# A change to a kernel

A Trainium2 kernel in Tile. Each change is traced through the code before it is run; then its result is given, and at the end why.

## The inputs

From the reference program:

~~~python
D_MODEL = 1024
BATCH = 1
SEQ = 512
DEPTH = 1
GRID_W = 64
N_HEADS = 8
HEAD_DIM = 64
ATTN_WIDTH = N_HEADS * HEAD_DIM
CONV_WIDTH = D_MODEL // 2
CONV_K = 3
WIN_ROWS_MAX = 8
WIN_COLS = 16
Q_COL_BLOCK = 16
KEY_COL_SPAN = 32
D_FF = 4 * D_MODEL
EPS = 1e-6
NEG_INF = -1e30
PROJ_SPLITS = [ATTN_WIDTH, ATTN_WIDTH, ATTN_WIDTH, CONV_WIDTH, CONV_WIDTH, CONV_WIDTH, D_MODEL]
PROJ_WIDTH = 3 * ATTN_WIDTH + 3 * CONV_WIDTH + 2 * D_MODEL
DEPTH_2 = 2
N_A_LAYERS = DEPTH_2 // 2
N_B_LAYERS = DEPTH_2 - N_A_LAYERS
D_FF_2 = 2816
RMS_EPS = 1e-6
RWKV_HEAD = 64
RWKV_HEADS = D_MODEL // RWKV_HEAD
DECAY_LORA = 64
AAA_LORA = 64
GATE_LORA = 128
GN_EPS = 64e-5
ATT_HEAD = 64
Q_HEADS = D_MODEL // ATT_HEAD
KV_HEADS = 4
GROUP = Q_HEADS // KV_HEADS
WINDOW = 128
BLOCK = 128
KV_WIDTH = KV_HEADS * ATT_HEAD
MASK_VALUE = -1e30
_drawn_inputs = setup_inputs
def setup_inputs(seed=0):
    out = dict(first_inputs(seed))
    for name, value in second_inputs(seed + 1).items():
        if name != "x":
            out[name + "_2"] = value
    return out
def setup_inputs(seed=0):
    import zlib
    import numpy as np
    out = dict(_drawn_inputs(seed))
    spreads = {}
    factors = {'q_norm_g': 8.0,
     'k_norm_g': 8.0,
     'rwkv_w1_2': 8.0,
     'rwkv_w2_2': 8.0,
     'rwkv_gn_b_2': 3.492,
     'attn_b_q_2': 8.0}
    for name, (base, spread) in spreads.items():
        noise = np.random.default_rng([zlib.crc32(name.encode()), seed]).standard_normal(out[name].shape)
        drawn = base * np.exp(spread * noise) if base else spread * noise
        out[name] = __import__('jax').numpy.asarray(drawn.astype(out[name].dtype))
    for name, factor in factors.items():
        out[name] = (out[name] * factor).astype(out[name].dtype)
    return out
~~~

## The kernel

This version passes the check below. Parts that the changes do not touch are left out, as marked.

~~~python
import bisect
import heapq
import math
from contextlib import ExitStack
import numpy as np
import concourse.bass as bass
import concourse.tile as tile
from concourse import mybir
from concourse._compat import with_exitstack
F32 = mybir.dt.float32
F32R = mybir.dt.float32r
I32 = mybir.dt.int32
# ... lines 13 to 15 left out
PSUM = bass.MemoryType.PSUM
P = 128
T = 512
D = 1024
DC = D // P
NEG = -1e30
NA = 54
# ... lines 23 to 34 left out
C_ID, C_ONES, C_BONES, C_UBLK, C_MA, C_SWA, C_SEL = 0, 128, 256, 384, 512, 640, 896
# ... lines 36 to 38 left out
class _Lane:
    def __init__(self):
        self.s, self.e = [], []
    def place(self, ready, dur):
        s, e = self.s, self.e
        i, t = bisect.bisect_right(e, ready), ready
        if i < len(s) and s[i] <= t:
            t, i = e[i], i + 1
        first, begin = i, t
        while i < len(s) and s[i] - t < dur:
            dur -= s[i] - t
            t, i = e[i], i + 1
        t += dur
        end = t
        if i > first or (first > 0 and e[first - 1] >= begin):
            if first > 0 and e[first - 1] >= begin:
                first -= 1
                begin = s[first]
            end = max(t, e[i - 1])
        s[first:i] = [begin]
        e[first:i] = [end]
        return t
class _Emit:
# ... lines 62 to 66 left out
        self.lanes = {k: _Lane() for k in ("act", "vt", "gp", "hw", "dma")}
# ... lines 68 to 77 left out
    def ready(self, aps):
        return max((self.w.get(k, 0.0) for ap in aps for k in self.keys(ap)), default=0.0)
# ... lines 80 to 97 left out
    def gate(self, outs, t):
        return max([t] + [self.seq.get(ap.tensor.tag, 0.0) for ap in outs if self.is_new(ap)])
    @staticmethod
    def is_dram(ap):
        return ap.space == bass.MemoryType.DRAM
    def is_new(self, ap):
        return not self.is_dram(ap) and ap.tensor.name not in self.begun
    def begin(self, outs, t):
        for ap in outs:
            if self.is_new(ap):
                self.begun.add(ap.tensor.name)
                self.seq[ap.tensor.tag] = max(self.seq.get(ap.tensor.tag, 0.0), t)
    def done(self, outs, aps, t, lat):
        for ap in aps:
            n = ap.tensor.name
# ... lines 113 to 119 stand in the diff
            n *= d
        if eng == "act":
            dur = 0.16 + n / 1400.0
        elif eng == "gp":
# ... lines 124 to 127 left out
        t = self.lanes[eng].place(self.gate(outs, self.ready(outs + ins)), dur)
        self.begin(outs, t - dur)
        self.done(outs, outs + ins, t, 0.1)
    def dma(self, out, in_):
# ... lines 132 to 138 stand in the diff
    def pe(self, out, ins, dur):
# ... lines 140 to 146 left out
    def spawn(self, gen, delay=0.0):
        handle = {"done": False}
        self.n += 1
        heapq.heappush(self.q, (self.now + delay, self.n, gen, handle))
        return handle
    def _one(self):
        due, _, gen, handle = heapq.heappop(self.q)
# ... lines 154 to 178 left out
        self.em, self.eng, self.name = em, eng, name
# ... lines 180 to 193 left out
def tile_net(ctx: ExitStack, tc: tile.TileContext, a: dict, out: bass.AP, dbg=None, stop=None):
# ... lines 195 to 202 left out
    dram = ctx.enter_context(tc.tile_pool(name="dram", bufs=1, space=bass.MemoryType.DRAM))
    uid = [0]
# ... lines 205 to 212 stand in the diff
        return hpool.tile([P, 256], F32, tag="h", name=nm("h"))
    def PS():
        t_ = psum.tile([P, T], F32, tag="m", name=nm("m"))
        em.new(t_, "m")
        return t_
# ... lines 218 to 220 left out
    em = _Emit()
    vt, gp, act = _Engine(em, nc.vector, "vt"), _Engine(em, nc.gpsimd, "gp"), _Engine(em, nc.scalar, "act")
    dma = _Engine(em, nc.sync, "sync").dma_start
    MUL, ADD, SUB, MAX = ALU.mult, ALU.add, ALU.subtract, ALU.max
    HALF = (slice(0, 256), slice(256, 512))
    FULL = slice(0, 512)
    cst = cpool.tile([P, NCST], F32, name="cst")
    vec = cpool.tile([P, NVEC], F32, name="vec")
    row = cpool.tile([P, NROW], F32, name="row")
    ident = cst[:, C_ID : C_ID + 128]
# ... lines 231 to 236 left out
    def V(name, i=0):
        c = _VEC[name] + i
        return vec[:, c : c + 1]
    def mm(out_, lhsT, rhs, start=True, stop=True):
        nc.tensor.matmul(out_, lhsT=lhsT, rhs=rhs, start=start, stop=stop)
        n = 1
        for d in rhs.shape[1:]:
            n *= d
        m = lhsT.shape[-1]
        em.pe(out_, [lhsT, rhs], 0.0025 + (n if rhs.dtype == F32R else max(n, m) * (3 if m == 64 else 4)) / 2400.0)
# ... lines 247 to 253 left out
    def tt(eng, out_, in0, in1, op):
        eng.tensor_tensor(out=out_, in0=in0, in1=in1, op=op)
    def copy(out_, in_, scale=None):
        if scale is None:
            act.activation(out=out_, in_=in_, func=AF.Copy)
        else:
            act.activation(out=out_, in_=in_, func=AF.Copy, scale=scale)
    def wload(src, n, rows=P, eng=None):
        raw = wpool.tile([P, 1024], F32, tag="wr", name=nm("wr"), bufs=3)
        hi = wpool.tile([P, 1024], F32R, tag="wh", name=nm("wh"))
        lo = wpool.tile([P, 1024], F32R, tag="wl", name=nm("wl"))
        for t_, tag in ((raw, "wr"), (hi, "wh"), (lo, "wl")):
            em.new(t_, tag)
        dma(out=raw[:rows, :n], in_=src)
        copy(hi[:rows, :n], raw[:rows, :n])
        tt(eng or vt, lo[:rows, :n], raw[:rows, :n], hi[:rows, :n].bitcast(F32), SUB)
        return hi, lo
    def split_into(pair, src, cols=FULL, scale=None, eng=None):
        hi, lo = pair[0][:, cols], pair[1][:, cols]
# ... lines 273 to 283 left out
    def gemm(ps, w, n, ks, xs, cols=FULL, first=None, last=None, eng=None):
        first, last = ks[0] if first is None else first, ks[1] - 1 if last is None else last
        hi, lo = wload(w[n, :, ks[0] * 128 : ks[1] * 128], (ks[1] - ks[0]) * 128, eng=eng)
# ... lines 287 to 293 left out
        for hf in range(2):
# ... lines 295 to 303 left out
        per = 1024 // ncol
# ... lines 305 to 314 left out
        vt.tensor_scalar(out=y.bitcast(I32), in0=v.bitcast(I32), scalar1=1, scalar2=None, op0=ALU.logical_shift_right)
        vt.tensor_scalar(out=y.bitcast(I32), in0=y.bitcast(I32), scalar1=-1.0, scalar2=float(0x5F3759DF), op0=MUL, op1=ADD)
        for _ in range(3):
# ... lines 318 to 320 left out
    class Stat:
# ... lines 322 to 326 left out
        def add(self, src, cols=FULL, eng=None):
            hs = [hf for hf in range(2) if cols in (FULL, HALF[hf])]
            if self.first[hs[0]]:
                act.activation(out=self.acc[:, cols], in_=src, func=AF.Square)
                for hf in hs:
                    self.first[hf] = False
            else:
# ... lines 334 to 339 stand in the diff
            ps = PS()
            for j in (2 * hf, 2 * hf + 1):
                mm(ps[:, j : j + 1], self.acc[:, j * 128 : (j + 1) * 128], onecol)
            y, v, t_ = self.s[:, 0:4][:, b], self.s[:, 4:8][:, b], self.s[:, 8:12][:, b]
            if self.pre is None:
                vt.tensor_scalar(out=v, in0=ps[:, b], scalar1=1.0 / D, scalar2=self.eps, op0=MUL, op1=ADD)
            else:
                pre = self.pre[:, b]
                vt.scalar_tensor_tensor(out=v, in0=ps[:, b], scalar=1.0 / D, in1=pre, op0=MUL, op1=MUL)
                tt(vt, v, v, pre, MUL)
                vt.tensor_scalar(out=v, in0=v, scalar1=self.eps, scalar2=None, op0=ADD)
            rsqrt_(y, v, t_)
            if self.pre is not None or self.post is not None:
                vt.scalar_tensor_tensor(out=y, in0=y, scalar=1.0 if self.post is None else self.post,
                                        in1=ones[:, 0:2] if self.pre is None else self.pre[:, b], op0=MUL, op1=MUL)
            if bcast:
                d = H()
                tt(vt, d.rearrange("p (j t) -> p j t", j=2), ident.unsqueeze(1).broadcast_to([P, 2, 128]),
                   y.unsqueeze(2).broadcast_to([P, 2, 128]), MUL)
                yield (d,)
                ps = PS()
                mm(ps[:, 0:256], ones, d)
                if self.rb is None:
                    self.rb = A()
                copy(self.rb[:, HALF[hf]], ps[:, 0:256])
            self.ready[hf] = True
# ... lines 366 to 386 left out
        t_ = A()
        dma(out=t_, in_=a["x"][:, c * T : (c + 1) * T])
# ... lines 389 to 396 left out
        st.add(x[c], eng=vt if c % 2 else gp)
    for hf in range(2):
# ... lines 399 to 401 left out
    def qk_part(part, pss):
# ... lines 403 to 411 left out
        f, tmp, v = s2[:, 0:32], s2[:, 32:64], ss[:, 0:32]
        v3, f3 = (t_.rearrange("p (j h) -> p j h", j=4) for t_ in (v, f))
        tt(vt, v3, v3, y1s[:, 0:4].unsqueeze(2).broadcast_to([P, 4, 8]), MUL)
        vt.tensor_scalar(out=v, in0=v, scalar1=1.0 / 64, scalar2=1e-6, op0=MUL, op1=ADD)
        rsqrt_(f, v, tmp)
        vt.scalar_tensor_tensor(out=f3, in0=f3, scalar=0.125 if part == 0 else 1.0,
                                in1=y1.unsqueeze(2).broadcast_to([P, 4, 8]), op0=MUL, op1=MUL)
# ... lines 419 to 431 left out
    for part in range(2):
        pss = [PS() for _ in range(4)]
        gemm_n(pss, a["w_qkv"][part], xs)
        if part == 0:
            em.until(st.all)
            rb = st.rb
            tt(vt, y1s[:, 0:4], y1, y1, MUL)
        hs.append(em.spawn(qk_part(part, pss)))
    dma(out=row, in_=a["row"])
# ... lines 441 to 444 left out
        t_ = A()
# ... lines 446 to 449 left out
        t_ = A()
        dma(out=t_[0:64, :], in_=vN[g // 2][64:128, :])
        dma(out=t_[64:128, :], in_=vN[g // 2 + 1][0:64, :])
# ... lines 453 to 459 left out
    def na_unit(hp, j, e):
        hd = 2 * hp + e
        pr = slice(64 * e, 64 * e + 64)
        def unit():
# ... lines 464 to 470 left out
            s_, st_ = H(), S()
# ... lines 472 to 495 left out
    with tc.tile_pool(name="bpool", bufs=3) as bias_p:
# ... lines 497 to 499 left out
        for i in range(4):
# ... lines 501 to 508 left out
            w0, w1, w2 = (V("conv_w", 4 * m + i) for m in range(3))
# ... lines 510 to 532 left out
        hi, lo = wload(a["w_br"][n], 1024)
# ... lines 534 to 540 left out
        mg.append(split(sg[0], eng=gp))
    h = []
    for c in range(DC):
        t_ = A()
        dma(out=t_, in_=a["x"][:, c * T : (c + 1) * T])
        h.append(t_)
    class Entry:
# ... lines 548 to 552 left out
        def add(self, c, cols=FULL):
            if self.xs:
                split_into(self.xs[c], h[c][:, cols], cols, V(self.gname, self.gidx + c))
            self.st.add(h[c][:, cols], cols)
            for hf in range(2):
                if cols in (FULL, HALF[hf]):
                    self.n[hf] += 1
                    if self.n[hf] == DC:
                        em.spawn(self.st.task(hf))
# ... lines 562 to 565 left out
        ps = PS()
# ... lines 567 to 571 left out
    for hf in range(2):
        cols = HALF[hf]
        for n, ps, (hi, lo) in zip(range(DC - 3, DC), pss, ws):
# ... lines 575 to 631 left out
    def post_norm(hf, o, so, gidx, on_h):
# ... lines 633 to 640 stand in the diff
                yield 0.0
# ... lines 642 to 645 left out
    def ffn(layer, i, en, on_h, perm=False):
# ... lines 647 to 650 left out
        st, so = en.st, None
        for lo_, hi_ in ((0, 8), (8, 16), (16, 22)):
            hid, waits = {}, []
            def hidden(j, pg, pu):
                hid[j] = pair()
                def fn():
                    s_ = A()
# ... lines 658 to 668 left out
                else:
                    waits.append(when(st.all, fn))
# ... lines 671 to 676 left out
            for j in js:
                if j >= 3:
                    em.until(lambda: all(w_["done"] for w_ in waits))
                pg, pu = PS(), PS()
# ... lines 681 to 696 left out
            if lo_ == 8:
# ... lines 698 to 702 left out
                so = Stat(pre=pre, post=0.5)
# ... lines 704 to 725 left out
    ffn(0, 0, en, en_r.add, perm=True)
# ... lines 727 to 731 left out
        dma(out=dst, in_=t_)
# ... lines 733 to 737 left out
    def fetch(src):
        t_ = A()
        dma(out=t_, in_=src)
        return t_
    def fetch_q(d, q, j):
        t_ = A()
        dma(out=t_.rearrange("p (q t) -> p q t", q=4),
                          in_=d[j // 2][4 * q : 4 * q + 4, :, (j % 2) * 128 : (j % 2 + 1) * 128].rearrange("q p t -> p q t"))
# ... lines 746 to 751 stand in the diff
        vt.tensor_scalar(out=um[:, 0:48], in0=vec[:, _VEC["mu"] : _VEC["mu"] + 48], scalar1=-1.0, scalar2=1.0, op0=MUL, op1=ADD)
# ... lines 753 to 762 stand in the diff
            return gp if turn[0] % 2 else vt
        def mix_chunk(i, c, hf):
            t_ = H()
            s0 = 1 if hf == 0 else 0
            m, um_ = V("mu", 8 * i + c), um[:, 8 * i + c : 8 * i + c + 1]
            uc = uh[hf, c]
# ... lines 769 to 779 left out
            split_into((hi, lo), t_, HW, eng=vt if c % 3 == 2 else gp)
            return hi, lo
        def norm_task(hf):
            cols = HALF[hf]
# ... lines 784 to 789 stand in the diff
                cc = (c % 2) * 256
                uh[hf, c] = t_[:, cc : cc + 256]
                vt.scalar_tensor_tensor(out=uh[hf, c], in0=h[c][:, cols], scalar=V("norm_g", 16 + c),
                                        in1=en_r.st.rb[:, cols], op0=MUL, op1=MUL)
                dma(out=hsp[c, :, cols], in_=h[c][:, cols])
# ... lines 795 to 809 stand in the diff
        em.spawn(mix_task())
# ... lines 811 to 813 left out
        def token_major(w, i, last):
            pss = [PS() for _ in range(4)]
            ws = [wload(w[:, k0 * 512 : (k0 + 2) * 512], 1024, eng=alt()) for k0 in range(0, DC, 2)]
            for hf in range(2):
                for k in range(DC):
                    hi, lo = ws[k // 2]
                    sl = slice((k % 2) * 512, (k % 2 + 1) * 512)
                    xh, xl = take(hf, i, k)
                    for jj in range(2):
                        tb = slice(jj * 128, (jj + 1) * 128)
                        ps = pss[2 * hf + jj]
                        em.need(ps, xh[:, tb], xl[:, tb], hi[:, sl], lo[:, sl])
# ... lines 826 to 831 stand in the diff
            for k in range(DC):
                xh, xl = take(hf, i, k)
                sl = slice(k * m, (k + 1) * m)
# ... lines 835 to 840 stand in the diff
            kraw, kk, ss = [], [], S()
            for j in range(4):
                t_ = A()
                copy(t_, pss[j])
                kraw.append(t_)
                q = A()
                tt(vt, q, pss[j], row[:, R_KK + 512 * wh : R_KK + 512 * wh + 512], MUL)
                kk.append(q)
            for j in range(4):
# ... lines 850 to 855 stand in the diff
            vt.tensor_scalar(out=v, in0=v, scalar1=1e-24, scalar2=None, op0=MAX)
            rsqrt_(f, v, tmp)
            for j in range(4):
                t3 = kk[j].rearrange("p (h d) -> p h d", h=8)
                tt(vt, t3, t3, f[:, 8 * j : 8 * j + 8].unsqueeze(2).broadcast_to([P, 8, 64]), MUL)
                for dst, src in ((kd_, kraw), (kkd, kk)):
# ... lines 862 to 865 left out
# ... lines 866 to 871 stand in the diff
            act.activation(out=mid[0:64, :], in_=ps[0:64, HW], func=AF.Tanh)
            vt.memset(mid[64:65, :], 1.0)
            for q in range(2):
                w2 = A()
                dma(out=w2[0:65, :], in_=a["w2"][:, q * 512 : (q + 1) * 512])
                for jj in range(2):
# ... lines 878 to 884 left out
                    for c in range(4):
                        mm(pl[:, c * 128 : (c + 1) * 128], sig[:, c * 128 : (c + 1) * 128], ublk)
# ... lines 887 to 892 stand in the diff
            for n in range(DC):
                p2 = PS()
                yield (p2, hi, lo, mh, ml)
                sl = slice(n * 128, (n + 1) * 128)
                mm3(p2[:, HW], hi[0:rows, sl], lo[0:rows, sl], mh[0:rows, :], ml[0:rows, :], True, True)
                done_(n, p2)
        def a_task(hf, ps):
            x_ = A(F32R)
            mh, ml = x_[:, 0:256], x_[:, 256:512]
            copy(mh[0:64, :], ps[0:64, HW])
            tt(vt, ml[0:64, :], ps[0:64, HW], mh[0:64, :].bitcast(F32), SUB)
            def fin(n, p2):
                t_ = H()
# ... lines 906 to 911 stand in the diff
# ... lines 912 to 915 left out
            def fin(n, p2):
                t_ = H()
# ... lines 918 to 923 stand in the diff
            for j in range(4):
                t_ = A()
                copy(t_, pss[j])
                spill(vd[j // 2][(j % 2) * 128 : (j % 2 + 1) * 128, wh * 512 : (wh + 1) * 512], t_)
                vn.append(t_)
            for j in range(4):
# ... lines 930 to 933 left out
# ... lines 934 to 943 stand in the diff
            yield (kk, aa)
            b_, k2 = A(), aa
            vt.scalar_tensor_tensor(out=b_, in0=kk, scalar=-1.0, in1=aa, op0=MUL, op1=MUL)
            for p in range(4):
                ps_ = slice(p * 128, (p + 1) * 128)
# ... lines 949 to 954 stand in the diff
# ... lines 955 to 957 left out
            vt.tensor_copy(pc[:, 0:8].rearrange("p (q c) -> p q c", q=4),
# ... lines 959 to 973 stand in the diff
                    gp.tensor_copy(e4[pr, :, 0:1], tv(kk, pr, c, 0, 1))
                    ob, ok = (0, 64) if e == 0 else (64, 0)
# ... lines 976 to 991 stand in the diff
                    pa = PS()
                    yield (pa, bk, ee)
                    for p in range(4):
                        mm(pa[:, p * 128 : (p + 1) * 128], bk[pr, p * 128 : (p + 1) * 128], ee[pr, p * 128 : (p + 1) * 128])
                    p4 = pa.rearrange("p (q f) -> p q f", q=4)
                    copy(f4[pr, c], p4[pr, :, 0:64])
                    tt(vt, rb4[pr, c], p4[pr, :, 64:128], mA[pr, 64:128].unsqueeze(1).broadcast_to([64, 4, 64]), MUL)
                    tt(vt, ee.rearrange("p (q f) -> p q f", q=4)[qr], p4[qr], mA[qr].unsqueeze(1).broadcast_to([64, 4, 128]), MUL)
                pn = PS()
                for p in range(4):
# ... lines 1002 to 1095 stand in the diff
        zq = {}
        def gn_task(q, j, py):
            while ("g", j // 2) not in flags:
                yield 0.3
            bon, gg = fetch(bond[q, j]), fetch_q(gd, q, j)
# ... lines 1101 to 1107 stand in the diff
            vt.tensor_reduce(out=mean, in_=y3, axis=AX.X, op=ADD)
            vt.tensor_scalar(out=mean, in0=mean, scalar1=1.0 / 64, scalar2=None, op0=MUL)
            tt(gp, y3, y3, mean.unsqueeze(2).broadcast_to([P, 8, 64]), SUB)
            sq = A()
            act.activation(out=sq, in_=yn, func=AF.Square)
            vt.tensor_reduce(out=v, in_=sq.rearrange("p (h d) -> p h d", h=8), axis=AX.X, op=ADD)
# ... lines 1114 to 1116 left out
            pt = PS()
            yield (pt, yn)
            for p in range(4):
                transpose(pt[:, p * 128 : (p + 1) * 128], yn[:, p * 128 : (p + 1) * 128])
            y_ = A()
            for p in range(4):
                ps_ = slice(p * 128, (p + 1) * 128)
# ... lines 1124 to 1129 stand in the diff
                if key not in zq:
                    zq[key] = pair()
                src = y_[:, pp * 256 : (pp + 1) * 256].rearrange("p (q t) -> p q t", q=2)
# ... lines 1133 to 1138 stand in the diff
            def SV():
                return ipool.tile([P, T], F32, tag="sv", name=nm("sv"), bufs=7)
            sv_next = SV()
            for e in range(2):
                gp.memset(sv_next[64 * e : 64 * e + 64, :].rearrange("p (q e d) -> p q e d", q=4, e=2)[:, :, e, :], 0.0)
            for c in range(8):
                j, par = c // 2, c % 2
# ... lines 1146 to 1155 left out
                ee = [E.pop((q, e, c)) for e in range(2)]
# ... lines 1157 to 1166 left out
                for p in range(4):
                    for e in range(2):
                        hr = slice(64 * e, 64 * e + 64)
                        mm(pu[hr, p * 64 : p * 64 + 64], TT[q, j][hr, (par * 4 + p) * 64 : (par * 4 + p + 1) * 64],
                           rr[hr, p * 64 : p * 64 + 64])
                for e in range(2):
# ... lines 1173 to 1179 stand in the diff
                    for p in range(4):
                        for e in range(2):
                            mm(psn[64 * e : 64 * e + 64, p * 64 : p * 64 + 64], bkn[:, p * 128 + 64 * e : p * 128 + 64 * e + 64],
                               uv4[:, p, e, :])
                    stt = H()
                    if snat is None:
                        copy(stt, psn[:, 0:256])
# ... lines 1187 to 1190 left out
                    sn4 = sv_next.rearrange("p (q e d) -> p q e d", q=4, e=2)
# ... lines 1192 to 1206 stand in the diff
        em.spawn(prep_task())
        for wh in range(2):
# ... lines 1209 to 1218 stand in the diff
            for hf in range(2):
                for k in range(DC):
                    xh, xl = take(hf, R_, k)
                    sl = slice(k * 128, (k + 1) * 128)
                    em.need(ps, hi[:, sl], lo[:, sl], xh, xl)
# ... lines 1224 to 1229 stand in the diff
                spill(rd[hf][n], t_[:, HALF[hf]])
            if n % 4 == 3:
                flags["r", n // 4] = True
        for hf in range(2):
            mixed[hf, R_] = None
        for q in range(2):
            em.spawn(scan_task(q))
        for wh in range(2):
# ... lines 1238 to 1244 stand in the diff
            xz = {k: tuple(t_[:, (k % 2) * 256 : (k % 2 + 1) * 256] for t_ in zq[hf, k // 2]) for k in range(DC)}
            if hf == 1:
                h = [A() for _ in range(DC)]
# ... lines 1248 to 1258 stand in the diff
        def __init__(self, *args):
            self.args, self.e = args, None
        def add(self, c, cols=FULL):
            if self.e is None:
                self.e = Entry(*self.args)
            self.e.add(c, cols)
# ... lines 1265 to 1273 left out
    with tc.tile_pool(name="ipool", bufs=1) as ipool:
# ... lines 1275 to 1304 left out
        t_ = A()
# ... lines 1306 to 1313 left out
        t_ = kvpool.tile([P, 256], F32, name=nm("vsh"))
        vt.scalar_tensor_tensor(out=t_, in0=vss[j][:, 0:256], scalar=en_kv.st.y[:, j : j + 1],
                                in1=row[:, R_BV : R_BV + 256], op0=MUL, op1=ADD)
# ... lines 1317 to 1326 left out
    vt.tensor_scalar(out=bq[:, 0:8], in0=vec[:, _VEC["b_q"] : _VEC["b_q"] + 8], scalar1=0.125, scalar2=None, op0=MUL)
# ... lines 1328 to 1337 left out
    def sw_unit(n, j, e):
# ... lines 1339 to 1341 left out
        def unit():
# ... lines 1343 to 1348 left out
            s_, st_ = H(), S()
# ... lines 1350 to 1359 left out
            pt = PS()
# ... lines 1361 to 1381 left out
        ps = PS()
# ... lines 1383 to 1387 left out
    so = Stat()
    en = Entry("norm_g", 48 + 32)
    for hf in range(2):
        if hf == 1:
            em.until(lambda: att1["done"])
        cols = HALF[hf]
# ... lines 1394 to 1400 left out
        dma(out=out[:, c * T : (c + 1) * T][:, cols], in_=h[c][:, cols])
# ... lines 1402 to 1408 left out
    same = (i[:, None] // 64) == (i[None, :] // 64)
# ... lines 1410 to 1496 left out
def kernel(**inputs):
# ... lines 1498 to 1503 left out
    for name, arr in packed.items():
        arrays[f"in_{name}_dram"] = arr
        aps[name] = nc.dram_tensor(f"in_{name}_dram", arr.shape, F32, kind="ExternalInput").ap()
# ... lines 1507 to 1512 left out
~~~

## The check

Each version is built for the chip and then run in the instruction-level simulator with its race detector on. The run must end, and the outputs must be finite and agree with the reference within bounds. A version can fail by a data race, a semaphore race, a deadlock, NaN or inf, wrong values, a read of memory that it has not written, or a refusal by the build. The simulator fills memory that was never written with NaN and refuses most reads of bytes that still belong to an earlier tile. Tile gives a tile its slot at its first write; tiles of one tag take their slots in the order in which the code first writes them, while other ready work may be reordered; a deadlock over slots is found when the kernel is built.

## Change 1, to the kernel above

~~~diff
--- before.py
+++ after.py
@@ -113,7 +113,7 @@
             self.r[n] = max(self.r.get(n, 0.0), t)
         for ap in outs:
             for k in self.keys(ap):
-                self.w[k] = t + lat
+                self.w[k] = max(self.w.get(k, 0.0), t + lat) if self.is_dram(ap) else t + lat
     def op(self, eng, name, outs, ins):
         n = 1
         for d in (ins[0] if name == "tensor_reduce" else outs[0]).shape[1:]:
@@ -132,7 +132,7 @@
         n = 4
         for d in out.shape:
             n *= d
-        t = self.lanes["hw"].place(self.gate([out], self.ready([out, in_])), 0.46)
+        t = self.lanes["hw"].place(self.gate([out], self.ready([in_] if self.is_dram(out) else [out, in_])), 0.46)
         self.begin([out], t - 0.46)
         t = self.lanes["dma"].place(t + 0.6, n / 340e3 + 0.05)
         self.done([out], [out, in_], t, 1.4)
@@ -205,8 +205,14 @@
     def nm(s):
         uid[0] += 1
         return f"{s}{uid[0]}"
+    live = [0]
     def A(dt=F32):
+        live[0] += 1
         return apool.tile([P, T], dt, tag="a", name=nm("a"))
+    def free(n):
+        live[0] -= n
+    def room(n):
+        return live[0] + n <= NA
     def S():
         return spool.tile([P, 64], F32, tag="s", name=nm("s"))
     def H():
@@ -334,6 +340,7 @@
                 q = A()
                 act.activation(out=q[:, cols], in_=src, func=AF.Square)
                 tt(eng or gp, self.acc[:, cols], self.acc[:, cols], q[:, cols], ADD)
+                free(1)
         def task(self, hf, bcast=True):
             b = slice(2 * hf, 2 * hf + 2)
             yield (self.acc[:, HALF[hf]],)
@@ -633,8 +640,9 @@
         yield from so.task(hf)
         cols = HALF[hf]
         for c in range(DC):
-            tt(gp if c % 4 == 3 else vt, o[c][:, cols], o[c][:, cols], so.rb[:, cols], MUL)
-            vt.scalar_tensor_tensor(out=h[c][:, cols], in0=o[c][:, cols], scalar=V("norm_g", gidx + c),
+            oc = o[c] if o[c].shape[1] == 256 else o[c][:, cols]
+            tt(gp if c % 4 == 3 else vt, oc, oc, so.rb[:, cols], MUL)
+            vt.scalar_tensor_tensor(out=h[c][:, cols], in0=oc, scalar=V("norm_g", gidx + c),
                                     in1=h[c][:, cols], op0=MUL, op1=ADD)
             on_h(c, cols)
             if c % 2:
@@ -746,6 +754,7 @@
         return t_
     def rwkv():
         nonlocal h
+        live[0] = 8 + 8 + 4
         uh = {}
         edge = S()
         um, oka = S(), S()
@@ -753,10 +762,11 @@
         vt.tensor_scalar(out=oka[:, 0:8], in0=vec[:, _VEC["k_a"] : _VEC["k_a"] + 8], scalar1=-1.0, scalar2=1.0, op0=MUL, op1=ADD)
         HW = slice(0, 256)
         R_, W_, K_, V_, A_, G_ = range(6)
-        ORDER = [(0, K_), (1, K_), (0, W_), (0, A_), (0, G_), (1, W_), (1, A_), (1, G_), (0, R_), (1, R_), (0, V_), (1, V_)]
+        ORDER = [(0, K_), (1, K_), (0, W_), (0, A_), (0, R_), (1, R_), (0, V_), (1, V_), (1, W_), (1, A_), (0, G_), (1, G_)]
         mixed = {x: [] for x in ORDER}
         made, used, flags = [0], [0], {}
         AHEAD = 28
+        MARGIN = [1]
         turn = [0]
         def alt():
             turn[0] += 1
@@ -784,6 +794,8 @@
             while not en_r.st.ready[hf]:
                 yield 0.25
             yield (en_r.st.rb[:, cols],)
+            if hf == 1:
+                free(8 + 2)
             for c in range(DC):
                 if c % 2 == 0:
                     t_ = A()
@@ -795,15 +807,18 @@
                 if hf == 0:
                     vt.tensor_copy(edge[:, c : c + 1], uh[0, c][:, 255:256])
                 yield (uh[hf, c],)
+            if hf == 1:
+                free(8 + 2)
         def mix_task():
             for hf, i in ORDER:
                 for c in range(DC):
-                    while made[0] >= used[0] + AHEAD or (hf, c) not in uh:
+                    while made[0] >= used[0] + AHEAD or (hf, c) not in uh or not room(MARGIN[0]):
                         yield 0.25
                     mixed[hf, i].append(mix_chunk(i, c, hf))
                     made[0] += 1
-                    if i == V_:
+                    if i == G_:
                         uh.pop((hf, c))
+                        free(c % 2)
                     yield mixed[hf, i][max(c - 2, 0)]
         for hf in range(2):
             em.spawn(norm_task(hf))
@@ -826,6 +841,7 @@
                         mm3(ps, xh[:, tb], xl[:, tb], hi[:, sl], lo[:, sl], k == 0, k == DC - 1)
                     if last:
                         used[0] += 1
+                        free(1)
             return pss
         def lora1(hi, lo, m, hf, i):
             ps = PS()
@@ -835,6 +851,7 @@
                 em.need(ps[:m, HW], hi[:, sl], lo[:, sl], xh, xl)
                 mm3(ps[:m, HW], hi[:, sl], lo[:, sl], xh, xl, k == 0, k == DC - 1)
                 used[0] += 1
+                free(1)
             mixed[hf, i] = None
             return ps
         def keys_task(wh, pss):
@@ -850,6 +867,7 @@
                 sq = A()
                 act.activation(out=sq, in_=kk[j], func=AF.Square)
                 vt.tensor_reduce(out=ss[:, 8 * j : 8 * j + 8], in_=sq.rearrange("p (h d) -> p h d", h=8), axis=AX.X, op=ADD)
+                free(1)
                 yield (ss,)
             s2 = S()
             f, tmp, v = s2[:, 0:32], s2[:, 32:64], ss[:, 0:32]
@@ -866,6 +884,7 @@
                     t_ = A()
                     copy(t_, ps)
                     spill(dst[wh, j], t_)
+                    free(2)
                 flags["k", j // 2, wh] = j % 2 == 1
         def decay_task(hf, ps):
             mid = H()
@@ -887,6 +906,8 @@
                     t_ = A()
                     copy(t_, pl)
                     spill(lgd[q, 2 * hf + jj], t_)
+                    free(2)
+                free(1)
             flags["lg", hf] = True
         def lora2(hf, w, rows, mh, ml, done_):
             hi, lo = wload(a[w], 1024, rows=rows)
@@ -906,6 +927,7 @@
                 act.activation(out=t_, in_=p2[:, HW], func=AF.Sigmoid, bias=V("a0", n))
                 spill(ad[hf][n], t_)
             yield from lora2(hf, "a2", 64, mh, ml, fin)
+            free(1)
             flags["a", hf] = True
         def g_task(hf, ps):
             mid = H()
@@ -918,6 +940,7 @@
                 copy(t_, p2[:, HW])
                 spill(gd[hf][n], t_)
             yield from lora2(hf, "g2", 128, mh, ml, fin)
+            free(1)
             flags["g", hf] = True
         def values_task(wh, pss):
             vn = []
@@ -934,10 +957,18 @@
                 t_ = A()
                 copy(t_, ps)
                 spill(vtd[wh, j], t_)
+                free(2)
                 flags["v", j // 2, wh] = j % 2 == 1
         E, ARB, BKN, TT, PC, F = {}, {}, {}, {}, {}, {}
         done = {"prep": -1, "scan": [-1, -1], "z": [-1, -1]}
-        fsc, xsc, tsc = ([dram.tile([4, 8, 2, 2, 1024], F32, name=f"{n_}{b}") for b in range(2)] for n_ in ("fsc", "xsc", "tsc"))
+        fsc = [dram.tile([2, 32, 1024], F32, name=f"fsc{j}") for j in range(4)]
+        xsc = [dram.tile([2, 8, 128, 64], F32, name=f"xsc{j}") for j in range(4)]
+        zero = A()
+        free(1)
+        gp.memset(zero, 0.0)
+        for j in range(4):
+            for q in range(2):
+                dma(out=xsc[j][q].rearrange("u (x y) i -> (u x) (y i)", x=16), in_=zero)
         def prep(q, j):
             kk, aa = fetch(kkd[q, j]), fetch_q(ad, q, j)
             k_, lg, r_ = fetch(kd_[q, j]), fetch(lgd[q, j]), fetch_q(rd, q, j)
@@ -949,6 +980,7 @@
                 act.activation(out=k2[:, ps_], in_=aa[:, ps_], func=AF.Identity, scale=V("k_a", 4 * q + p),
                                bias=oka[:, 4 * q + p : 4 * q + p + 1])
             tt(vt, k2, k2, k_, MUL)
+            free(1)
             yield (lg, r_)
             ip, pp_ = A(), lg
             act.activation(out=ip, in_=lg, func=AF.Exp, scale=-1.0)
@@ -959,15 +991,17 @@
                            pp_.rearrange("p (q c t) -> p q c t", q=4, c=2)[:, :, :, 63])
             def tv(t_, pr, c, x0=0, x1=64):
                 return t_.rearrange("p (q c t) -> p q c t", q=4, c=2)[pr, :, c, x0:x1]
-            bks = []
+            ff, rb_t = A(), A()
+            F[q, j], ARB[q, j] = ff, rb_t
+            f4 = ff.rearrange("p (c q f) -> p c q f", c=2, q=4)
+            rb4 = rb_t.rearrange("p (c q f) -> p c q f", c=2, q=4)
             for c in range(2):
-                bk = A()
-                bks.append(bk)
+                bk, cg = A(), 2 * j + c
                 b4 = bk.rearrange("p (q f) -> p q f", q=4)
                 for e in range(2):
                     pr = slice(64 * e, 64 * e + 64)
                     ee = A()
-                    E[q, e, 2 * j + c] = ee
+                    E[q, e, cg] = ee
                     e4 = ee.rearrange("p (q f) -> p q f", q=4)
                     tt(vt, e4[pr, :, 64:128], tv(r_, pr, c), tv(pp_, pr, c), MUL)
                     tt(gp, e4[pr, :, 1:64], tv(kk, pr, c, 1, 64), tv(pp_, pr, c, 0, 63), MUL)
@@ -976,16 +1010,6 @@
                     tt(gp if e else vt, b4[pr, :, ob : ob + 64], tv(b_, pr, c), tv(ip, pr, c), MUL)
                     tt(vt, b4[pr, :, ok : ok + 64], tv(k2, pr, c), tv(ip, pr, c), MUL)
                     yield (k2,)
-            rk = A()
-            for p in range(4):
-                ps_ = slice(p * 128, (p + 1) * 128)
-                vt.scalar_tensor_tensor(out=rk[:, ps_], in0=r_[:, ps_], scalar=V("r_k", 4 * q + p), in1=k2[:, ps_], op0=MUL, op1=MUL)
-            ff, rb_t = A(), A()
-            F[q, j], ARB[q, j] = ff, rb_t
-            f4 = ff.rearrange("p (c q f) -> p c q f", c=2, q=4)
-            rb4 = rb_t.rearrange("p (c q f) -> p c q f", c=2, q=4)
-            for c in range(2):
-                bk, cg = bks[c], 2 * j + c
                 for e in range(2):
                     pr, qr = slice(64 * e, 64 * e + 64), slice(64 - 64 * e, 128 - 64 * e)
                     ee = E[q, e, cg]
@@ -1002,94 +1026,98 @@
                     transpose(pn[:, p * 128 : (p + 1) * 128], bk[:, p * 128 : (p + 1) * 128])
                 BKN[q, cg] = A()
                 copy(BKN[q, cg], pn)
+                free(1)
+            free(4)
             f8 = ff.rearrange("p (u f) -> p u f", u=8)
             for e in range(2):
                 for b in range(2):
                     r0 = 64 * e + 32 * b
-                    dma(out=fsc[j // 2][2 * (j % 2) + q, :, e, b, :].rearrange("u (s t) -> s u t", s=32),
+                    dma(out=fsc[j].rearrange("b (q u e) (s t) -> b q e s u t", q=2, e=2, s=32)[b, q, e],
                         in_=f8[r0 : r0 + 32, :, 32 * b : 32 * b + 32])
+            rk = A()
+            for p in range(4):
+                ps_ = slice(p * 128, (p + 1) * 128)
+                vt.scalar_tensor_tensor(out=rk[:, ps_], in0=r_[:, ps_], scalar=V("r_k", 4 * q + p), in1=k2[:, ps_], op0=MUL, op1=MUL)
+            free(2)
             prepped[0] += 1
-            if prepped[0] % 4 == 0:
-                em.spawn(inverse(j // 2))
+            if prepped[0] % 2 == 0:
+                em.spawn(inverse(j))
+            em.spawn(bonus(q, j, rk))
+        def bonus(q, j, rk):
             while not flags.get(("v", j // 2, q)):
                 yield 0.3
             vT = fetch(vtd[q, j])
+            yield (vT, rk)
             pbn = PS()
             yield (pbn, rk)
             mm(pbn, bones, rk)
             tt(vt, vT, pbn, vT, MUL)
             spill(bond[q, j], vT)
-        def inverse(jp):
-            at, X = (ipool.tile([P, 1024], F32, tag=s_, name=f"{s_}{jp}") for s_ in ("iat", "ix"))
-            dma(out=at, in_=fsc[jp].rearrange("a b e d f -> (a b e d) f"))
+            free(2)
+        def inverse(j):
+            at = ipool.tile([P, 1024], F32, tag="iat", name=nm("iat"))
+            X = A()
+            for w in range(2):
+                dma(out=at[64 * w : 64 * w + 64, :], in_=fsc[j].rearrange("b u f -> (b u) f"))
             gp.memset(X, 0.0)
-            gp.memset(X[:, 0:1024:33], 1.0)
-            X4, A4 = (t_.rearrange("u (k i) -> u k i", k=32) for t_ in (X, at))
+            for w in range(2):
+                gp.memset(X[64 * w : 64 * w + 64, w:T:34], 1.0)
+            yield (at, X)
+            X4, A4 = X.rearrange("u (k i) -> u k i", i=32), at.rearrange("u (k i) -> u k i", k=32)
             for i in range(31):
-                m = 31 - i
-                sh = [P, i + 1, m]
+                m, r = 31 - i, i // 2 + 1
+                sh = [P, r, m]
                 tmp = H()
-                o = tmp[:, 0 : (i + 1) * m].rearrange("u (k i) -> u k i", i=m)
-                xo = X4[:, 0 : i + 1, i + 1 : 32]
-                tt(vt, o, X4[:, 0 : i + 1, i : i + 1].broadcast_to(sh), A4[:, i : i + 1, i + 1 : 32].broadcast_to(sh), MUL)
+                o = tmp[:, 0 : r * m].rearrange("u (k i) -> u k i", i=m)
+                xo = X4[:, 0:r, i + 1 : 32]
+                tt(vt, o, X4[:, 0:r, i : i + 1].broadcast_to(sh), A4[:, i : i + 1, i + 1 : 32].broadcast_to(sh), MUL)
                 tt(vt, xo, xo, o, ADD)
-                if i % 4 == 3:
-                    yield (X[:, 0:1],)
-            dma(out=xsc[jp].rearrange("a b e d f -> (a b e d) f"), in_=X)
-            for s_ in range(2):
-                tr = A()
-                vt.tensor_copy(tr.rearrange("u (i k) -> u i k", i=16), X4[:, :, 16 * s_ : 16 * s_ + 16].rearrange("u k i -> u i k"))
-                dma(out=tsc[jp].rearrange("a b e d f -> (a b e d) f")[:, s_ * 512 : (s_ + 1) * 512], in_=tr)
+            xd = xsc[j].rearrange("q u (e b k w) (c i) -> b w c (q u e) k i", e=2, b=2, w=2, c=2)
+            for w in range(2):
+                for b in range(2):
+                    p0 = 64 * w + 32 * b
+                    dma(out=xd[b, w, b], in_=X4[p0 : p0 + 32])
+            free(1)
             tiles = []
             for q in range(2):
-                for j in (2 * jp, 2 * jp + 1):
-                    t_, t11 = A(), H()
-                    t8, t4 = t_.rearrange("p (u f) -> p u f", u=8), t_.rearrange("p (c q f) -> p c q f", c=2, q=4)
-                    gp.memset(t_, 0.0)
-                    a_ = 2 * (j % 2) + q
-                    for e in range(2):
-                        for b in range(2):
-                            r0 = 64 * e + 32 * b
-                            dma(out=t8[r0 : r0 + 32, :, 32 * b : 32 * b + 32],
-                                in_=xsc[jp][a_, :, e, b, :].rearrange("u (k i) -> k u i", k=32))
-                        dma(out=t11[64 * e : 64 * e + 32, :].rearrange("p (u f) -> p u f", u=8),
-                            in_=tsc[jp][a_, :, e, 0, :].rearrange("u (k i) -> k u i", k=32))
-                    tiles.append((j, q, t_, t4, t11))
-                    yield (t_, t11)
-            for j, q, t_, t4, t11 in tiles:
+                t_ = A()
+                dma(out=t_.rearrange("p (u i) -> p u i", u=8), in_=xsc[j][q].rearrange("u p i -> p u i"))
+                tiles.append(t_)
+            RA, RB = ([slice(64 * e + o_, 64 * e + o_ + 32) for e in range(2)] for o_ in (0, 32))
+            UE = [(u, e, slice(u * 32, u * 32 + 32)) for u in range(8) for e in range(2)]
+            for q in range(2):
+                t_, f = tiles[q], F.pop((q, j))
+                t8 = t_.rearrange("p (u i) -> p u i", u=8)
+                pt = PS()
+                yield (pt, t_)
+                for u, e, cs in UE:
+                    mm(pt[RA[e], cs], t8[RA[e], u, 0:32], ident[RA[e], RA[e]])
+                t11 = H()
+                for e in range(2):
+                    copy(t11[RA[e], :], pt[RA[e], 0:256])
                 pg = PS()
-                yield (pg, F[q, j], t11)
-                for c in range(2):
-                    for p in range(4):
-                        for e in range(2):
-                            ra, rb_ = slice(64 * e, 64 * e + 32), slice(64 * e + 32, 64 * e + 64)
-                            cs = slice((c * 4 + p) * 32, (c * 4 + p + 1) * 32)
-                            mm(pg[rb_, cs], F[q, j][ra, (c * 4 + p) * 64 + 32 : (c * 4 + p) * 64 + 64], t11[ra, cs])
+                yield (pg, t11)
+                for u, e, cs in UE:
+                    mm(pg[RB[e], cs], f[RA[e], u * 64 + 32 : u * 64 + 64], t11[RA[e], cs])
                 g_ = H()
                 for e in range(2):
-                    rb_ = slice(64 * e + 32, 64 * e + 64)
-                    copy(g_[rb_, :], pg[rb_, 0:256])
-                F.pop((q, j))
+                    copy(g_[RB[e], :], pg[RB[e], 0:256])
                 pw = PS()
-                yield (pw, g_, t_)
-                for c in range(2):
-                    for p in range(4):
-                        for e in range(2):
-                            ra, rb_ = slice(64 * e, 64 * e + 32), slice(64 * e + 32, 64 * e + 64)
-                            cs = slice((c * 4 + p) * 32, (c * 4 + p + 1) * 32)
-                            mm(pw[ra, cs], g_[rb_, cs], t4[rb_, c, p, 32:64])
+                yield (pw, g_)
+                for u, e, cs in UE:
+                    mm(pw[RA[e], cs], g_[RB[e], cs], t8[RB[e], u, 32:64])
                 for e in range(2):
-                    ra = slice(64 * e, 64 * e + 32)
-                    copy(t4[ra, :, :, 32:64], pw[ra, 0:256].rearrange("p (c q f) -> p c q f", c=2, q=4))
+                    copy(t8[RA[e], :, 32:64], pw[RA[e], 0:256].rearrange("p (u i) -> p u i", u=8))
                 TT[q, j] = t_
-            done["inv"] = jp
+                free(1)
         prepped, scanned = [0], [0]
         def prep_task():
             for n in range(8):
-                hf, q, j = n // 4, (n // 2) % 2, 2 * (n // 4) + n % 2
+                j, q = n // 2, n % 2
+                hf = j // 2
                 while not all(flags.get(n_) for n_ in (("k", hf, q), ("lg", hf), ("a", hf), ("r", q))):
                     yield 0.3
-                while n >= prepped[0] + 2 or n >= scanned[0] + (5 if used[0] == 96 else 4) or (n == 3 and used[0] < 84):
+                while n >= prepped[0] + 2 or not room(14):
                     yield 0.3
                 em.spawn(prep(q, j))
                 yield 0.3
@@ -1101,7 +1129,7 @@
             yn = A()
             y4 = yn.rearrange("p (q e d) -> p q e d", q=4, e=2)
             for e in range(2):
-                copy(y4[:, :, e, :], py[e][:, 0:256].rearrange("p (q d) -> p q d", q=4))
+                copy(y4[:, :, e, :], py[:, 256 * e : 256 * e + 256].rearrange("p (q d) -> p q d", q=4))
             y3 = yn.rearrange("p (h d) -> p h d", h=8)
             s = S()
             mean, v, f, tmp = (s[:, 8 * i : 8 * i + 8] for i in range(4))
@@ -1124,6 +1152,7 @@
                 act.activation(out=y_[:, ps_], in_=pt[:, ps_], func=AF.Identity, scale=V("gn_g", 4 * q + p), bias=V("gn_b", 4 * q + p))
             tt(vt, y_, y_, bon, ADD)
             tt(vt, y_, y_, gg, MUL)
+            free(4)
             hf, jj = j // 2, j % 2
             for pp in range(2):
                 key = (hf, 2 * q + pp)
@@ -1133,6 +1162,7 @@
                 hi, lo = (t_.rearrange("p (q t) -> p q t", q=2)[:, :, jj * 128 : (jj + 1) * 128] for t_ in zq[key])
                 copy(hi, src)
                 tt(vt, lo, src, hi.bitcast(F32), SUB)
+            free(1)
             done["z"][q] = j
         def scan_task(q):
             snat = py = None
@@ -1173,7 +1203,7 @@
                     hr = slice(64 * e, 64 * e + 64)
                     vt.tensor_copy(uv4[hr, :, e, :], pu[hr, 0:256].rearrange("p (q d) -> p q d", q=4))
                 if par == 0:
-                    py = [PS(), PS()]
+                    py = PS()
                 yield (uv,)
                 if c < 7:
                     psn = PS()
@@ -1192,15 +1222,18 @@
                     for e in range(2):
                         hr = slice(64 * e, 64 * e + 64)
                         tt(vt, sn4[hr, :, e, :], st3[hr], pc3[hr].broadcast_to([64, 4, 64]), MUL)
+                    free(1)
                     snat = H()
                     tt(gp, snat.rearrange("p (q d) -> p q d", q=4), st3, pc3.broadcast_to([P, 4, 64]), MUL)
                 for e in range(2):
                     hr = slice(64 * e, 64 * e + 64)
                     for p in range(4):
-                        yo = py[e][par * 64 : par * 64 + 64, p * 64 : p * 64 + 64]
+                        yo = py[par * 64 : par * 64 + 64, e * 256 + p * 64 : e * 256 + p * 64 + 64]
                         mm(yo, ee[e][:, p * 128 + 64 : p * 128 + 128], sv4[:, p, e, :], True, False)
                         mm(yo, ARB[q, j][hr, (par * 4 + p) * 64 : (par * 4 + p + 1) * 64], uv4[hr, p, e, :], False, True)
+                free(2 if c < 7 else 3)
                 if par == 1:
+                    free(2)
                     em.spawn(gn_task(q, j, py))
                     TT.pop((q, j)), ARB.pop((q, j)), PC.pop((q, j))
                     scanned[0] += 1
@@ -1209,10 +1242,15 @@
             em.spawn(keys_task(wh, token_major(a["w_k"][wh], K_, wh == 1)))
         for hf in range(2):
             mixed[hf, K_] = None
-        lw = [wload(a[n_], 8 * m, eng=vt) for n_, m in (("w1", 64), ("a1", 64), ("g1", 128))]
-        for hf in range(2):
-            for (hi, lo), m, i, task in zip(lw, (64, 64, 128), (W_, A_, G_), (decay_task, a_task, g_task)):
-                em.spawn(task(hf, lora1(hi, lo, m, hf, i)))
+        LORA = {W_: ("w1", 64, decay_task), A_: ("a1", 64, a_task), G_: ("g1", 128, g_task)}
+        def loras(items):
+            lw = {}
+            for hf, i in items:
+                n_, m, task = LORA[i]
+                if i not in lw:
+                    lw[i] = wload(a[n_], 8 * m, eng=vt)
+                em.spawn(task(hf, lora1(*lw[i], m, hf, i)))
+        loras([(0, W_), (0, A_)])
         for n in range(DC):
             ps = PS()
             hi, lo = wload(a["w_r"][n], 1024, eng=alt())
@@ -1224,6 +1262,7 @@
                     mm3(ps[:, HALF[hf]], hi[:, sl], lo[:, sl], xh, xl, k == 0, k == DC - 1)
                     if n == DC - 1:
                         used[0] += 1
+                        free(1)
             t_ = A()
             copy(t_, ps)
             for hf in range(2):
@@ -1238,7 +1277,7 @@
             em.spawn(values_task(wh, token_major(a["w_v"][wh], V_, wh == 1)))
         for hf in range(2):
             mixed[hf, V_] = None
-        o = [A() for _ in range(DC)]
+        loras([(1, W_), (1, A_), (0, G_), (1, G_)])
         so = Stat()
         for hf in range(2):
             em.until(lambda: min(done["z"]) >= 2 * hf + 1)
@@ -1248,11 +1287,16 @@
                 for n in range(DC):
                     dma(out=h[n], in_=hsp[n])
                 em.spawn(post_norm(0, o, so, 24, en_f1.add))
+            o = []
             for n in range(DC):
                 ps = PS()
                 gemm(ps[:, HALF[hf]], a["rwkv_w_o"], n, (0, 8), xz, slice(0, 256))
-                copy(o[n][:, HALF[hf]], ps[:, HALF[hf]])
-                so.add(o[n][:, HALF[hf]], HALF[hf], eng=vt)
+                if n % 2 == 0:
+                    t_ = A()
+                o.append(t_[:, (n % 2) * 256 : (n % 2 + 1) * 256])
+                copy(o[n], ps[:, HALF[hf]])
+                so.add(o[n], HALF[hf], eng=vt)
+            free(8)
         em.spawn(post_norm(1, o, so, 24, en_f1.add))
     en_f1 = None
     class _Lazy:
~~~

### Trace

**Step 1. Hunks in order.**
- `done`/`dma`: the timing model only, with no instruction of its own.
- `live`, `free`, `room`: a host-side count of tag "a" tiles against NA = 54.
- `post_norm`: accepts 256-column `o` entries.
- `rwkv`: new ORDER, a `room` gate on mixing, and `uh` popped at G_.
- `fsc`, `xsc`: now one DRAM tile per j; `tsc` goes; `xsc` is zero-filled from `zero`.
- `prep`: bk built per c, rk later, `bonus` split off.
- `inverse`: per j, X is [P,512] in tag "a", transpose moved to the PE.
- `py`: one PSUM tile instead of two.
- LoRA order split in two; `o` becomes half-width tiles.

**Step 2. Inverse layout.** `fsc[j]` is [2,32,1024]. The write view `"b (q u e) (s t) -> b q e s u t"` has u = 8, s = 32, t = 32. Each slice is 32×8×32, equal to `f8[r0:r0+32, :, 32b:32b+32]`. The read `"b u f -> (b u) f"` gives 64 rows, loaded twice, at partitions 0–63 and 64–127. Row 32b + 16q + 2u + e therefore holds one block, and every row of `at` is written.

**Step 3. Does X hold an identity?** With i = 32, X4 has 16 k-rows. For w = 0, `w:T:34` hits 0, 34, …, 510, which is k=0,i=0; k=1,i=2; …; k=15,i=30. For w = 1 it hits 1, 35, …, 511. Slot k is thus matrix row 2k+w.

At i = 0, r = 1 and m = 31. At i = 15, r = 8 and m = 16, 128 elements. At i = 30, r = 16 and m = 1. The largest r·m is near 136, inside H's 256 columns.

Is any row missed? For w = 0, rows 2k ≤ i need k ≤ i//2, which r covers. For w = 1 with i even, the last included row is i+1, whose column i is still zero, so the extra product adds nothing. The recurrence is the old one.

**Step 4. Scatter to xsc.** In `"q u (e b k w) (c i) -> b w c (q u e) k i"`, k = 16. The strides are e 4096, u 8192, q 65536, so (q u e) is one uniform dimension of 32. `xd[b, w, b]` is [32,16,32], matching `X4[p0:p0+32]` with p0 = 64w+32b, the rows of step 2. Row e·64+b·32+2k+w, columns 32b+i, is the right diagonal block.

Who writes the off-diagonal blocks? `dma(out=xsc[j][q]..., in_=zero)` covers [128,512] for each q, which is all 8·128·64 elements. Tile orders the overlapping DRAM accesses, so zero, scatter and fetch follow in code order. The fetch `"u p i -> p u i"` leaves no unwritten byte.

**Step 5. PE transpose.** `mm(pt[RA[e], cs], t8[RA[e], u, 0:32], ident[RA[e], RA[e]])` has K = 32, M = 32, N = 32, and yields X11 transposed, what `tsc` used to supply. Row tile 64e writes quadrant 2e, so two row tiles share the bank but not a quadrant. The Trainium skill's PSUM page measures collisions per bank × quadrant. `t11` is written and read on RA only, `g_` on RB only. `pw` fills `t8[RA, :, 32:64]`, previously zero. The layout (u i) with u = c·4+p agrees with the scan's `(par * 4 + p) * 64`.

**Step 6. Merged py.** Columns are e·256 + p·64, so the maximum is 256+192+64 = 512: one bank. Is one accumulation group broken by another's start? Each `yo` gets start, then stop, before the next begins; no yield separates them. A later start clears only bits of closed groups in that bank and its quadrants, and the Trainium skill says that data stay.

Row tiles are the sharper question: the second matmul uses `hr`, rows 0–63 for e = 0 and 64–127 for e = 1, now into the same bank and quadrants. Between the two stands `ee[e][:, ...]`, K = 128, which occupies both row halves. It follows the e = 0 matmul through the shared rows, and the e = 1 matmul follows it likewise. TensorE matmuls complete in program order according to the TensorE page, and Tile keeps same-bank queue order. No two distinct half-row tiles are neighbours into this bank. par = 0 and par = 1 use different quadrants, and `gn_task` starts after both.

**Step 7. Moved reads in prep.** `rk` now follows both c passes. It reads `r_` and `k2`, and neither is overwritten: `pp_` reuses `lg`, `k2` reuses `aa`. bk is complete on both e halves before its matmuls.

Can `inverse(j)` start before both halves of j are spilled? `prepped` rises after the fsc DMAs, and preps go out as (j,0), (j,1). Only two run at once, with the earlier one ahead at each same step; nothing inside now waits for a flag. An overtake is not shown.

Can gn read `bond` unwritten? `bonus` waits for v, then makes two short yields, while gn lies behind the inverse, two scan chunks and the g flag. The scan's own waits are left out.

**Step 8. Ordering of mixes.** Main consumption is K, W0, A0, R, V, W1, A1, G0, G1, identical to ORDER. `uh` pops at G_, the last user for each hf. `lw[G_]` serves both halves in one call.

**Step 9. Slots of tag "a".** After norm, live = 20 − 20 + 8 for uh = 8; mixes add at most 28, giving 36. `room(14)` then passes at 50. A prep peaks near 15 and leaves ff, rb_t, four ee, two BKN and rk: 9. With 8+9+28 = 45, the next prep waits; V and the LoRAs drain without it, so the gate cannot lock the host loop. The main program needs prep only at `done["z"]`, after all mixes are consumed.

Scan releases 3 per chunk plus 2 per pair, 8 per (q, j). The check is not a reservation: mixing with margin 1 may take slots a running prep still needs. But those mixes are freed by matmuls that themselves write PSUM, not an "a" tile. A cycle is possible but not shown.

**Step 10. Output halves.** Four tiles hold eight halves; `post_norm(0, o, ...)` captures the old list before `o = []`. `oc` has 256 columns like `so.rb[:, cols]`, and the operands are in SBUF.

**Step 11. Weighing.** No certain fault was found. The remaining risk is a slot deadlock in tag "a", then the merged `py`. The riskiest new access is the second matmul into `py`, closed by the intervening K = 128 matmul `mm(yo, ee[e][:, ...], ..., True, False)`. The forecast is a pass.

Verdict before the run: it passes the check (chance of passing: 72 in 100).

### Result

The version failed with a data race.

~~~text
PsumBankConflict: PSUM bank conflict (core 0): PE WRITE(m2169_11832) and the earlier PE WRITE(m2169_11832) both use PSUM bank 7, partitions 0-31, and nothing orders them: the earlier instruction is PE instruction #6565 and engine PE is only synchronized with PE instructions through #6513. PSUM collision: two Tensor Engine matmuls from different row tiles (stationary operands at SBUF partitions 0 and 64, tiling mode 64x64) write the same PSUM bank quadrant (partitions 0-63 and 0-63) without ordering. The PE array runs different row tiles of one tiling mode concurrently; on trn2 this is NRT error 1004 (PSUM_COLLISION) at 4 or more fp32 columns per matmul and silently wrong sums at 1-2 columns.
Prior Instruction I-11934 :  PE Matmult out=[dt.float32@m2169_11832_set+192:[[512, 64], [1, 64]]] in=[dt.float32@sv2157_11749_set+384:[[512, 64], [1, 64]], dt.float32@a1768_10017_set+192:[[512, 64], [1, 64]]] start_tensor_calc=False stop_tensor_calc=True tile_size=(64, 64) tile_position=(0, 0) 
Current Instruction I-11936 :  PE Matmult out=[dt.float32@m2169_11832_set+256:[[512, 64], [1, 64]]] in=[dt.float32@sv2157_11749_set+32832:[[512, 64], [1, 64]], dt.float32@a1768_10017_set+32768:[[512, 64], [1, 64]]] start_tensor_calc=False stop_tensor_calc=True tile_size=(64, 64) tile_position=(64, 0) 
~~~

## Trying a fix

The prior matmul writes m2169_11832 at +192 with tile_position (0, 0): the `ARB` matmul for par 0, e = 0, p = 3. The current one writes +256 (256 + 0) at (64, 0): e = 1, p = 0. Both reach partitions 0-63 of bank 7. `py = PS()` put both halves in one bank. Step 6 took the K = 128 matmul between them for an ordering; PE is synchronized only through #6513, short of #6565, so it is none. The repair can put a wait or an explicit drain between the halves. Two banks would also do, but would hold one more PSUM tile in each scan across both chunks. A VectorE read of `py` after e = 0 makes the e = 1 matmuls wait, and the finished `ee[0]` takes its output. The printed inverse and `pu` matmuls send each row tile to its own quadrants.

~~~diff
--- before.py
+++ after.py
@@ -1232,4 +1232,7 @@
                         mm(yo, ee[e][:, p * 128 + 64 : p * 128 + 128], sv4[:, p, e, :], True, False)
                         mm(yo, ARB[q, j][hr, (par * 4 + p) * 64 : (par * 4 + p + 1) * 64], uv4[hr, p, e, :], False, True)
+                    if e == 0:
+                        tr = slice(par * 64, par * 64 + 64)
+                        vt.tensor_copy(ee[0][tr, 0:1], py[tr, 255:256])
                 free(2 if c < 7 else 3)
                 if par == 1:
~~~

Column 255 belongs to e = 0, p = 3, so the read waits for the last row-0 matmul. Tile serializes two engines on one bank, so the first e = 1 matmul waits for the read, and PE order carries the rest. No tile is added; `ee[0]` has no later printed reader. par 1 uses other quadrants. Shifted host timing could expose a slot cycle or an early `bond` fetch, and values after this race are untested; a pass remains likelier. Chance of passing: 77 in 100.

The patched version passed the check.

The run confirms that a VectorE read between the halves gives the checker its ordering, and the single PSUM tile stays; the patched version was not run on a chip. It is a cure: in each chunk, e = 1 waits for the last e = 0 matmul. It gives up issuing the halves back to back and adds a VectorE copy whose value goes unused.

## Why change 1 failed

Between two TensorE writes into one PSUM tile Tile gives queue order only, which does not suffice across row tiles of one tiling mode in one bank quadrant; the Trainium skill's PSUM page leaves that synchronisation to software. Before the change, `[PS(), PS()]` gave each row tile its own bank. That page measured error 1004 at 4 or more fp32 columns; here there are 64. Whether the full-height matmul would keep this pair apart on a chip was not tried.

The trace in hindsight. Step 6 went wrong. It named the risky pair, then closed it with "Between the two stands `ee[e][:, ...]`, K = 128, which occupies both row halves". It assumed that sharing rows with a third matmul orders the outer two, and that completion in program order prevents a collision. The TensorE page's in-order start and end still allows overlap between row tiles, with starts about 4 ns apart. The same-bank queue order that the step cited has row tiles as its exception.

Listing stationary start partition against bank and quadrant would have shown it: both values of e write `py[par * 64 : par * 64 + 64, ...]`, from different row tiles. The earlier `[PS(), PS()]` had kept these apart, so dropping it deserved suspicion.

Step 11 repeated the false closure: it called the second matmul into `py` "closed by the intervening K = 128 matmul" and ranked the slot deadlock above it. Step 5 applied the right test to `RA` and `RB`, whose row tiles reach different quadrants. Step 9's possible slot deadlock was not shown; those lines also stand in the patched version, which passed, so its build did not meet it.

To carry over. When a change merges PSUM tiles, list for each matmul the stationary operand's start partition beside its bank and quadrant; two row tiles of one tiling mode in one bank quadrant need real ordering, separate PSUM tiles, different quadrants or a single row tile, and a K=128 matmul issued between them did not count as ordering here.
